# A change to a kernel

A Trainium2 kernel in raw Bass. Each change is traced through the code before it is run; then its result is given, and at the end why.

## The inputs

From the reference program:

~~~python
D_MODEL = 2048
BATCH = 1
SEQ = 1024
DEPTH = 1
D_MIX = D_MODEL
D_CONV = D_MIX // 2
CONV_GROUPS = 8
CONV_WIDTH = 31
D_SSD = D_MIX - D_CONV
SSD_HEAD_DIM = 64
SSD_HEADS = D_SSD // SSD_HEAD_DIM
SSD_GROUPS = 2
SSD_STATE = 128
SSD_CONV_WIDTH = 4
SSD_CHUNK = 128
SSD_XBC = D_SSD + 2 * SSD_GROUPS * SSD_STATE
D_IN_TOTAL = 2 * D_CONV + D_SSD + SSD_XBC + SSD_HEADS
N_EXPERTS = 32
N_EXPERT_GROUPS = 8
EXPERTS_PER_GROUP = N_EXPERTS // N_EXPERT_GROUPS
TOP_K = 2
D_EXPERT = 512
MOE_BLOCK = 128
EPS = 1e-6
kernel_name = "hymba_conformer_ssd_grouped_moe_adaln"
_drawn_inputs = setup_inputs
def setup_inputs(seed: int = 0) -> dict:
    key = jax.random.key(seed)
    ks = jax.random.split(key, 26)
    f32 = jnp.float32
    n = lambda k, s, sc: jax.random.normal(k, s, f32) * sc
    gn = SSD_GROUPS * SSD_STATE
    dt0 = jnp.exp(jax.random.uniform(ks[13], (DEPTH, SSD_HEADS), f32)
                  * (np.log(0.1) - np.log(1e-3)) + np.log(1e-3))
    return {
        "x": n(ks[0], (BATCH, SEQ, D_MODEL), 1.0),
        "c": n(ks[1], (BATCH, D_MODEL), 1.0),
        "w_mod": n(ks[2], (DEPTH, D_MODEL, 6 * D_MODEL), 0.5 * D_MODEL ** -0.5),
        "b_mod": n(ks[3], (DEPTH, 6 * D_MODEL), 0.02),
        "norm1_w": 1.0 + n(ks[4], (DEPTH, D_MODEL), 0.02),
        "w_in": n(ks[5], (DEPTH, D_MODEL, D_IN_TOTAL), D_MODEL ** -0.5),
        "conv_dw_w": n(ks[6], (DEPTH, CONV_WIDTH, D_CONV), CONV_WIDTH ** -0.5),
        "conv_dw_b": n(ks[7], (DEPTH, D_CONV), 0.02),
        "conv_ln_w": 1.0 + n(ks[8], (DEPTH, D_CONV), 0.02),
        "conv_ln_b": n(ks[9], (DEPTH, D_CONV), 0.02),
        "ssd_conv_w": n(ks[10], (DEPTH, SSD_CONV_WIDTH, SSD_XBC), SSD_CONV_WIDTH ** -0.5),
        "ssd_conv_b": n(ks[11], (DEPTH, SSD_XBC), 0.02),
        "a_log": jnp.log(jax.random.uniform(ks[12], (DEPTH, SSD_HEADS), f32, 1.0, 16.0)),
        "dt_bias": dt0 + jnp.log(-jnp.expm1(-dt0)),
        "d_skip": 1.0 + n(ks[14], (DEPTH, SSD_HEADS), 0.02),
        "ssd_norm_w": 1.0 + n(ks[15], (DEPTH, D_SSD), 0.02),
        "w_out": n(ks[16], (DEPTH, D_MIX, D_MODEL), D_MIX ** -0.5),
        "norm2_w": 1.0 + n(ks[17], (DEPTH, D_MODEL), 0.02),
        "w_router": n(ks[18], (D_MODEL, N_EXPERTS), D_MODEL ** -0.5),
        "router_bias": n(ks[19], (N_EXPERTS,), 0.01),
        "w_gate": n(ks[20], (DEPTH, N_EXPERTS, D_MODEL, D_EXPERT), D_MODEL ** -0.5),
        "w_up": n(ks[21], (DEPTH, N_EXPERTS, D_MODEL, D_EXPERT), D_MODEL ** -0.5),
        "w_down": n(ks[22], (DEPTH, N_EXPERTS, D_EXPERT, D_MODEL), D_EXPERT ** -0.5),
        "final_norm_w": 1.0 + n(ks[23], (D_MODEL,), 0.02),
    }
def setup_inputs(seed=0):
    import zlib
    import numpy as np
    out = dict(_drawn_inputs(seed))
    spreads = {}
    factors = {'norm1_w': 3.723,
     'conv_dw_b': 13.842,
     'conv_ln_w': 21.635,
     'conv_ln_b': 23.286,
     'ssd_conv_b': 10.229,
     'd_skip': 51.264,
     'ssd_norm_w': 18.681,
     'final_norm_w': 8.13,
     'norm2_w': 4.422}
    for name, (base, spread) in spreads.items():
        noise = np.random.default_rng([zlib.crc32(name.encode()), seed]).standard_normal(out[name].shape)
        drawn = base * np.exp(spread * noise) if base else spread * noise
        out[name] = __import__('jax').numpy.asarray(drawn.astype(out[name].dtype))
    for name, factor in factors.items():
        out[name] = (out[name] * factor).astype(out[name].dtype)
    return out
~~~

## The kernel

This version passes the check below. Parts that the changes do not touch are left out, as marked.

~~~python
from contextlib import ExitStack
import numpy as np
import concourse.bass as bass
from concourse import mybir
F32 = mybir.dt.float32
U32 = mybir.dt.uint32
I32 = mybir.dt.int32
F32R = mybir.dt.float32r
ALU = mybir.AluOpType
ACT = mybir.ActivationFunctionType
X = mybir.AxisListType.X
ds = bass.ds
P = 128
D = 2048
KT = D // P
SEQ = 1024
TT = SEQ // P
DC = 1024
DS = 1024
CT = DC // P
TAPS = 31
STAPS = 4
XBC = DS + 4 * P
XT = XBC // P
H = 16
HD = 64
COL_G, COL_Z, COL_XBC, COL_DT = DC, 2 * DC, 2 * DC + DS, 2 * DC + DS + XBC
E = 32
G = 8
FE = 512
# ... lines 31 to 37 left out
V_TAP, V_CB, V_LNW, V_LNB, V_STAP, V_SB, V_SNW, V_D, NV = 0, 31, 32, 33, 34, 38, 39, 40, 41
class Order:
    def __init__(self, eng, sem, base=0):
        self.eng, self.sem, self.base, self.n = eng, sem, base, 0
    def __call__(self, ins):
        self.n += 1
        ins.then_inc(self.sem, 1)
        self.eng.wait_ge(self.sem, self.base + self.n)
def hybrid_layer(nc, x, c, w_mod, b_mod, norm1_w, w_in, conv_dw_w, conv_dw_b, conv_ln_w, conv_ln_b,
# ... lines 47 to 49 left out
    w_mod, w_in, w_out = w_mod[0], w_in[0], w_out[0]
# ... lines 51 to 65 left out
    def sem(name):
        assert name not in sems
        sems[name] = nc.alloc_semaphore(name=name)
        return sems[name]
# ... lines 70 to 73 left out
    def sb(stack, name, shape, dt=F32):
        return stack.enter_context(nc.sbuf_tensor(name, shape, dt))
    def row_of(v):
        return v.rearrange("(a n) -> a n", a=1) if len(v.shape) == 1 else v
    def bcast(v, n):
        return row_of(v).broadcast_to((P, n))
    with top:
        ps = top.enter_context(nc.psum_tensor("ps", [P, 8 * 512], F32))
        ident = sb(top, "ident", [P, P])
        ones = sb(top, "ones", [P, P])
# ... lines 84 to 86 left out
        epsc = sb(top, "epsc", [P, 1])
        vecs = sb(top, "vecs", [P, XT, NV])
        dtt = sb(top, "dtt", [P, TT, H])
        da = sb(top, "da", [P, TT, H])
        gw = sb(top, "gw", [P, TT, 2])
        ssqp = sb(top, "ssqp", [P, TT, 4])
        cact = sb(top, "cact", [P, KT])
        ph01 = ExitStack()
        h_at = nc.sbuf_base
        hT = sb(ph01, "hT", [P, KT, SEQ])
# ... lines 97 to 128 stand in the diff
                    pool.memset(ident[:], 0.0).then_inc(s_const, 1)
                    pool.memset(ones[:], 1.0).then_inc(s_const, 1)
                    pool.memset(mean[:], 1.0 / P).then_inc(s_const, 1)
                    pool.memset(tri[:], 1.0).then_inc(s_const, 1)
                    pool.memset(tris[:], 1.0).then_inc(s_const, 1)
                    pool.memset(epsc[:], EPS).then_inc(s_const, 1)
                    pool.memset(vecs[:], 0.0).then_inc(s_const, 1)
                    pool.wait_ge(s_const, 7)
                    pool.affine_select(out=ident[:], in_=ident[:], compare_op=ALU.not_equal, fill=1.0,
                                       base=0, pattern=[[-1, P]], channel_multiplier=1).then_inc(s_const, 1)
                    pool.affine_select(out=tri[:], in_=tri[:], compare_op=ALU.is_ge, fill=0.0,
# ... lines 140 to 304 stand in the diff
                    pool.wait_ge(s_wu[0], 2 * (NA + NB))
                    pool.tensor_copy(wdh, wdt).then_inc(s_wdr, 1)
# ... lines 307 to 312 stand in the diff
                    s = k % 3
                    act.wait_ge(s_w[s], 32 * it + 16 * (k // 3) + 16)
                    act.wait_ge(s_wu[s], 2 * it + k // 3)
                    act.activation(wih[:, s, :, :], wraw_i[:, s, :, :], ACT.Copy).then_inc(s_wr, 1)
                def split_w(dve, k, it):
                    s = k % 3
# ... lines 319 to 332 stand in the diff
                                                     x_[:, t, 512 * h:512 * h + 512],
                                                     start=(t == 0 and n == 0), stop=(t == KT - 1 and n == 2))
                        last.then_inc(s_wu[s], 1)
                def stat(pe, src, done):
                    for h in range(2):
                        last = pe.matmul(ps[:, 3072 + 512 * h:3584 + 512 * h], mean[:], src[:, 512 * h:512 * h + 512],
                                         start=True, stop=True)
                    last.then_inc(done, 1)
                def pe_mean(pe, n):
                    pe.wait_ge(s_conv, n)
                    pe.wait_ge(s_sd, n - 1)
                    stat(pe, acc, s_mean)
                def pe_var(pe, n):
                    pe.wait_ge(s_sq, n)
# ... lines 347 to 354 stand in the diff
                        pe.wait_ge(s_u, it)
                        proj(pe, 1, it)
                        pe_mean(pe, it)
                        pe.wait_ge(s_z, it)
                        proj(pe, 2, it, halves=(0,))
                        pe_var(pe, it)
# ... lines 361 to 364 left out
                    with pe.Fori(1, NB) as it:
                        for r in range(3):
                            pe.wait_ge(s_pad, 3 * it - 2 + r)
# ... lines 368 to 389 left out
                def act_finish(act, n, tile):
                    act.wait_ge(s_nrm, n)
                    act.activation(sq[:], dd[:], ACT.Silu, scale=vecs[:, tile, V_LNW:V_LNW + 1].rearrange("p a b -> p (a b)"),
                                   bias=vecs[:, tile, V_LNB:V_LNB + 1].rearrange("p a b -> p (a b)")).then_inc(s_y, 1)
# ... lines 394 to 409 left out
                def load_mod(act, row):
                    if row < 2 * KT:
                        b, t, m = row // KT, row % KT, row % 4
                        if row >= 4:
                            act.wait_ge(s_wm2u[m], row // 4)
                        act.dma_start(mslot[m], wm2_v[:, t, b * 1024 + 2 * D:(b + 1) * 1024 + 2 * D]).then_inc(s_wm2[m], 16)
                def store_mod(act, b):
                    act.wait_ge(s_wm2u[3], (b + 1) * (KT // 4))
                    act.dma_start(modp_d[b, :, :], macc2[:]).then_inc(s_ms, 16)
                def act_xbc(act, r, it):
                    n = 3 * it + r
                    act.wait_ge(s_cb, n + 1)
                    act.wait_ge(s_xs, 16 * n)
                    act.activation(sg[:], acc[:], ACT.Silu).then_inc(s_xo, 1)
                    act.wait_ge(s_xo, n + 1)
# ... lines 425 to 435 stand in the diff
                        if not first:
                            act_square(act, n)
                        round_w(act, 1, it + 1)
                        if not first:
                            act_sd(act, n)
                        round_w(act, 2, it + 1)
                        act_z(act, it)
                        if not first:
                            act_finish(act, n, ds(it - 1, 1))
                        round_w(act, 3, it + 1)
                        if last:
                            act_pad(act, 0, 0)
                        else:
# ... lines 449 to 458 stand in the diff
                    conv_step(NA - 1, last=True)
                    act.wait_ge(s_zs, 16 * NA)
                    round_w(act, 0, NA + 1)
                    act_square(act, NA)
                    round_w(act, 1, NA + 1)
                    act_sd(act, NA)
                    act_finish(act, NA, ds(NA - 1, 1))
                    act.dma_start(wdt, wi_v[:, :, COL_DT:COL_DT + H], allow_slow_non_contiguous=True).then_inc(s_dtl, 16)
                    act.wait_ge(s_ys, 16 * NA)
# ... lines 468 to 528 left out
                def dve_taps(dve, order, it, k0, k1):
                    for k in range(k0, k1):
# ... lines 531 to 535 left out
                        ins = dve.scalar_tensor_tensor(out=acc[:], in0=u[:, k:k + SEQ], scalar=vcur[:, V_TAP + k:V_TAP + k + 1],
# ... lines 537 to 558 left out
                def dve_mod(dve, row):
# ... lines 560 to 563 left out
                    if t == 0:
                        ins = dve.tensor_scalar(macc2[:], mslot[s], cact[:, t:t + 1], None, ALU.mult)
                    else:
                        ins = dve.scalar_tensor_tensor(out=macc2[:], in0=mslot[s], scalar=cact[:, t:t + 1],
# ... lines 568 to 570 left out
                def dve_xbc(dve, order, r, it):
                    n = 3 * it + r
                    dve.wait_ge(s_pad, n + 1)
                    dve.wait_ge(s_xo, n)
                    order(dve.tensor_scalar(acc[:], xpad[:, 0:SEQ], vcur3[:, r, V_STAP:V_STAP + 1],
                                            vcur3[:, r, V_SB:V_SB + 1], ALU.mult, ALU.add))
                    for k in range(1, STAPS):
                        ins = dve.scalar_tensor_tensor(out=acc[:], in0=xpad[:, k:k + SEQ],
                                                       scalar=vcur3[:, r, V_STAP + k:V_STAP + k + 1],
                                                       in1=acc[:], op0=ALU.mult, op1=ALU.add)
                        if k < STAPS - 1:
                            order(ins)
                    ins.then_inc(s_cb, 1)
                    dve.wait_ge(s_cb, n + 1)
# ... lines 585 to 609 stand in the diff
                        order = Order(dve, o_p1, it * per_it - (per_it - first))
                        dve_conv(dve, order, it)
                        assert order.n == per_it
                    order = Order(dve, o_p1, first + (NA - 1) * per_it)
                    split_w(dve, 0, NA + 1)
                    dve_centre(dve, NA)
# ... lines 616 to 672 left out
        with ExitStack() as st:
# ... lines 674 to 697 left out
            s_xdd, s_dx, s_sp, s_hst = (sem("xdd_ready"), sem("dx_ready"),
# ... lines 699 to 703 left out
            def col(a, j):
# ... lines 705 to 707 left out
            def half(a, g):
                return a[:, 8 * g:8 * g + 8, :]
            with nc.Block() as block:
                @block.sync
                def _(sp):
                    def load(j, b):
                        cols = ds(j * P, P) if not isinstance(j, int) else slice(j * P, (j + 1) * P)
                        sp.dma_start(xc[:, b, :, :], xbc_d[:, :, cols].rearrange("a p n -> p a n")).then_inc(s_ch[b], 16)
                        sp.dma_start(zc[:, b, :, :], zs_d[:, :, cols].rearrange("a p n -> p a n")).then_inc(s_ch[b], 16)
# ... lines 717 to 746 left out
                def pe_outputs(pe, j):
                    pe.wait_ge(s_hst, j)
                    for g in range(2):
                        pe.wait_ge(s_ops[g], j + 1)
                        pe.wait_ge(s_ce[g], j + 1)
                        for h in range(8 * g, 8 * g + 8):
                            q = h // 2
                            dst = ps[:, h * P:(h + 1) * P]
# ... lines 755 to 938 left out
            tmp = sb(st, "tmp", [P, 512])
# ... lines 940 to 959 left out
                def _(sp):
                    for q in range(2):
                        sp.dma_start(slot3[:, q, :], modp_d[q, :, :]).then_inc(s_mp, 16)
                    sp.dma_start(g1row[:], bcast(b_mod[:, 2 * D:3 * D], D)).then_inc(s_mp, 16)
                    with sp.Fori(0, 4) as n:
                        for i, k in enumerate(KORD):
                            sp.lower_val((n * 512 + k * (P * D)) * 4)
                            sp.wait_ge(s_wos[i % 2], 8 * n + max(0, i // 2 - 1))
                            sp.dma_start(wraw_o[:, i % 4, :], wo_v[:, k, ds(n * 512, 512)]).then_inc(s_wo[i % 4], 16)
# ... lines 969 to 1104 left out
            rows = sb(st, "rows", [P, 2, D])
# ... lines 1106 to 1157 left out
                def _(pool):
                    with pool.Fori(0, TT // 2) as i:
                        for b in range(2):
                            pool.lower_val((2 * i + b) * (P * D * 4))
                            pool.wait_ge(s_h2, 2 * i + b + 1)
                            pool.dma_start(h2_d[ds((2 * i + b) * P, P), :], h2c[:, b, :]).then_inc(s_h2s[b], 16)
                    for b in range(2):
                        pool.wait_ge(s_h2s[b], 16 * (TT // 2))
# ... lines 1166 to 1218 left out
        NP, NRAW, NSPL = 12, 6, 4
# ... lines 1220 to 1269 left out
                def _(sp):
                    sp.dma_start(biasr[:], row_of(router_bias).broadcast_to((P, E))).then_inc(s_bi, 16)
                    load_piece(sp, 0, GATE, 0, 0)
                    for m in range(NRAW - 1):
                        load_piece(sp, 0, *STREAM[m], m + 1)
                    sp.wait_ge(s_tab, 1)
                    sp.dma_start(items_d[:, :], itab[:]).then_inc(s_its, 16)
                    sp.dma_start(nitems_d[:, :], nit[0:1, :]).then_inc(s_its, 16)
                    sp.wait_ge(s_its, 32)
                @block.gpsimd
                def _(pool):
                    pool.iota(i128[:], [[1, P]], base=0, channel_multiplier=0).then_inc(s_io, 1)
                    pool.iota(ip[:], [[0, 1]], base=0, channel_multiplier=1).then_inc(s_io, 1)
                    pool.iota(iid[:], [[P, TT], [SEQ, 2]], base=1, channel_multiplier=1).then_inc(s_io, 1)
# ... lines 1284 to 1408 left out
        with ExitStack() as st:
# ... lines 1410 to 1431 left out
            BANK_G, BANK_U, BANK_D, BANK_H, BANK_X = 0, 512, 1024, 3072, 3584
# ... lines 1433 to 1572 left out
                def round_w(act, i, m, last=False):
                    act.wait_ge(s_we[raw(m)], 16 * raw_turn(i, m) + 16)
                    if not (isinstance(i, int) and spl_turn(i, m) == 0):
                        act.wait_ge(s_wu[spl(m)], spl_turn(i, m, last))
                    act.activation(whi[:, spl(m), :], wraw[:, raw(m), :], ACT.Copy).then_inc(s_whi, 1)
# ... lines 1578 to 1619 left out
                def split_w(dve, i, m, last=False):
                    dve.wait_ge(s_whi, i * NP + m + 2 - int(last and m > NEXT_GATE))
                    dve.tensor_tensor(wlo[:, spl(m), :], wraw[:, raw(m), :], whi[:, spl(m), :].bitcast(F32),
                                      ALU.subtract).then_inc(s_wsp[raw(m)], 1)
# ... lines 1624 to 1754 left out
~~~

## The check

Each version is built for the chip and then run in the instruction-level simulator with its race detector on. The run must end, and the outputs must be finite and agree with the reference within bounds. A version can fail by a data race, a semaphore race, a deadlock, NaN or inf, wrong values, a read of memory that it has not written, or a refusal by the build. The simulator fills memory that was never written with NaN and refuses most reads of bytes that still belong to an earlier tile.

## Change 1, to the kernel above

~~~diff
--- before.py
+++ after.py
@@ -97,32 +97,138 @@
         hl = nc.alloc_sbuf_tensor_at("hl", [P, KT, SEQ], F32R, offset=h_at)
         sh1 = sb(ph01, "sh1", [P, KT])
         sc1 = sb(ph01, "sc1", [P, KT])
-        s_const = sem("const_ready")
+        NA, NB = CT, XT // 3
+        ROWS, AHEAD = 3, 4
         with ExitStack() as st:
-            xin = sb(st, "xin", [P, 2, D])
-            junk = sb(st, "junk", [P, D])
-            xn = sb(st, "xn", [P, D])
+            hh_at = nc.sbuf_base
+            hh = sb(st, "hh", [P, KT, SEQ], F32R)
+            wraw_i = sb(st, "wraw_i", [P, 3, 8, P])
+            wih = sb(st, "wih", [P, 3, 8, P], F32R)
+            wil = sb(st, "wil", [P, 3, 8, P], F32R)
+            slot_at = nc.sbuf_base
+            wm2 = sb(st, "wm2", [P, 2, 1024])
+            macc2 = sb(st, "macc2", [P, 1024])
+            sg = sb(st, "sg", [P, SEQ])
+            sq_at = nc.sbuf_base
+            sq = sb(st, "sq", [P, SEQ])
+            acc_at = nc.sbuf_base
+            acc = sb(st, "acc", [P, SEQ])
+            dd = sb(st, "dd", [P, SEQ])
+            u_at = nc.sbuf_base
+            u = sb(st, "u", [P, TAPS - 1 + SEQ])
+            xpad = sb(st, "xpad", [P, STAPS - 1 + SEQ])
+            colv = sb(st, "colv", [P, 3, KT])
+            ccol = sb(st, "ccol", [P, KT])
             ssq = sb(st, "ssq", [P, TT])
             std = sb(st, "std", [P, TT])
             rstd = sb(st, "rstd", [P, TT])
-            wm = sb(st, "wm", [P, 4, 2 * D])
-            macc = sb(st, "macc", [P, 2 * D])
-            ccol = sb(st, "ccol", [P, KT])
-            bcol = sb(st, "bcol", [P, 2, KT])
-            n1col = sb(st, "n1col", [P, KT])
-            vrow = sb(st, "vrow", [V_D, XBC])
             dsk = sb(st, "dsk", [P, H])
-            s_col, s_vrow, s_vz = sem("columns_loaded"), sem("vrow_loaded"), sem("vrow_zeroed")
+            xin = nc.alloc_sbuf_tensor_at("xin", [P, TT, D], F32, offset=hh_at)
+            wmA = nc.alloc_sbuf_tensor_at("wmA", [P, 4, 1024], F32, offset=slot_at)
+            wmB = nc.alloc_sbuf_tensor_at("wmB", [P, 4, 1024], F32, offset=hh_at + 8 * SEQ * 4)
+            maccA = nc.alloc_sbuf_tensor_at("maccA", [P, 2, 1024], F32, offset=u_at)
+            maccB = nc.alloc_sbuf_tensor_at("maccB", [P, 2, 1024], F32, offset=hh_at + 14 * SEQ * 4)
+            junk = nc.alloc_sbuf_tensor_at("junk", [P, D], mybir.dt.bfloat16, offset=sq_at)
+            vrow = nc.alloc_sbuf_tensor_at("vrow", [V_D, XBC], F32, offset=acc_at)
+            mrow = nc.alloc_sbuf_tensor_at("mrow", [3 * KT, P], F32, offset=acc_at + XBC * 4)
+            htmp = (acc, dd, sq)
+            vcur = sb(st, "vcur", [P, NV])
+            vcur3 = sb(st, "vcur3", [P, 3, NV])
+            wdh = wih[:, 0, 0:2, :].rearrange("p a (t h) -> p (a t) h", h=H)
+            wdl = wil[:, 0, 0:2, :].rearrange("p a (t h) -> p (a t) h", h=H)
+            wdt = dd[:, 5 * TT * H:5 * TT * H + KT * H].rearrange("p (t h) -> p t h", h=H)
+            dtb = sb(st, "dtb", [P, H])
+            acol = sb(st, "acol", [P, H])
+            s_const = sem("const_ready")
+            s_cl, s_ml3, s_vrow, s_vz = sem("c_loaded"), sem("mod_rows_loaded"), sem("vrow_loaded"), sem("vrow_zeroed")
             s_cact = sem("c_activated")
-            s_x = [sem(f"x_loaded{b}") for b in range(2)]
-            s_wm = [sem(f"wmod_loaded{q}") for q in range(4)]
-            s_wmfree = [sem(f"wmod_summed{q}") for q in range(4)]
-            s_std, s_sqd, s_xn, s_xtr, s_xev = (sem("x_std"), sem("x_squared"), sem("x_normed"),
-                                                sem("x_transposed"), sem("x_evacuated"))
-            s_macc, s_mcol, s_vtr, o_p0 = (sem("macc_zeroed"), sem("mod_columns"),
-                                           sem("vecs_transposed"), sem("p0_order"))
-            wm_v = w_mod.rearrange("(p t) n -> t p n", t=KT)
+            s_x = [sem(f"x_loaded{j}") for j in range(TT)]
+            s_wm = [sem(f"wmod_loaded{q}") for q in range(8)]
+            s_wmfree = [sem(f"wmod_summed{q}") for q in range(8)]
+            s_std, s_sqd, s_xn, s_xtr, s_xev, s_rst = (sem("x_std"), sem("x_squared"), sem("x_normed"),
+                                                       sem("x_transposed"), sem("x_evacuated"), sem("x_rstd"))
+            s_mcol, s_vtr, s_colv, s_mods = sem("mod_columns"), sem("vecs_transposed"), sem("mod_rows_read"), sem("mods_ready")
+            dx = [dd[:, TT * H * n:TT * H * (n + 1)].rearrange("p (j h) -> p j h", h=H) for n in range(5)]
+            s_w = [sem(f"w_in_loaded{s}") for s in range(3)]
+            s_wr, s_wsp = sem("w_in_rounded"), [sem(f"w_in_split{s}") for s in range(3)]
+            s_wu = [sem(f"w_in_used{s}") for s in range(3)]
+            s_mt, s_mh, s_hlp, s_hld, s_wdr, s_wds = (sem("h_modulated"), sem("h_rounded"), sem("h_split_by_gpsimd"),
+                                                      sem("h_split_by_vector"), sem("w_dt_rounded"), sem("w_dt_split"))
+            mslot = [wm2[:, 0, :], wm2[:, 1, :], sq[:], u[:, TAPS - 1:]]
+            s_wm2 = [sem(f"wmod2_loaded{b}") for b in range(4)]
+            s_wm2u = [sem(f"wmod2_summed{b}") for b in range(4)]
+            s_dtl, s_sig, s_u, s_z, s_conv = (sem("dt_inputs_loaded"), sem("g_sigmoid"), sem("u_ready"),
+                                              sem("z_silu"), sem("conv_done"))
+            s_mean, s_d, s_sq, s_var, s_sd, s_nrm = (sem("mean_done"), sem("centred"), sem("squared"),
+                                                     sem("var_done"), sem("sd_done"), sem("normed"))
+            s_y, s_zs, s_ys, s_ms = sem("conv_out"), sem("z_stored"), sem("y_stored"), sem("modp_stored")
+            s_pad, s_dtc, s_dtt = sem("xbc_padded"), sem("dt_copied"), sem("dt_transposed")
+            s_cb, s_xo, s_xs = sem("xbc_conv_done"), sem("xbc_silu"), sem("xbc_stored")
+            s_pz, s_dtp, s_dx, s_de, o_p1, o_p1b, o_p1c = (sem("pads_zeroed"), sem("dt_projected"), sem("dt_exp_in"),
+                                                    sem("dt_exp_out"), sem("p1a_order"), sem("p1b_order"), sem("p1c_order"))
+            wi_v = w_in.rearrange("(t p) n -> p t n", p=P)
+            wm2_v = w_mod.rearrange("(p t) n -> p t n", t=KT)
+            NPC = 2 * KT
+            def wm_slot(i):
+                return (wmA if i < NPC or i % 8 < 4 else wmB)[:, i % 4, :]
+            def wm_turn(i):
+                if i < NPC:
+                    return i % 4, i // 4
+                m = (i - NPC) % 8
+                return m, (i - NPC) // 8 + (NPC // 4 if m < 4 else 0)
+            def wm_acc(i):
+                return (maccA, maccB)[i // NPC][:, i % 2, :]
+            def by_vector(t):
+                return t >= KT // 2 and t % 2 == 0
+            def split_wait(eng, t):
+                if by_vector(t):
+                    eng.wait_ge(s_hld, (t - KT // 2) // 2 + 1)
+                else:
+                    eng.wait_ge(s_hlp, t + 1 if t < KT // 2 else KT // 2 + (t - KT // 2) // 2 + 1)
             with nc.Block() as block:
+                @block.sync
+                def _(sp):
+                    for j in range(TT):
+                        sp.dma_start(xin[:, j, :], x[j * P:(j + 1) * P, :]).then_inc(s_x[j], 16)
+                    def first(k):
+                        q, r = k // 3, k % 3
+                        if q > 0:
+                            sp.wait_ge(s_wsp[r], 1)
+                        sp.dma_start(wraw_i[:, r, :, :], wi_v[:, 8 * q:8 * q + 8, ds((COL_G, 0, COL_Z)[r], P)]
+                                     ).then_inc(s_w[r], 16)
+                    def mod_piece(i):
+                        m, turn = wm_turn(i)
+                        if turn > 0:
+                            sp.wait_ge(s_wmfree[m], turn)
+                        if i == NPC + 4:
+                            sp.wait_ge(s_xtr, 4 * TT)
+                        col = (i % 2) * D + i // NPC * 1024
+                        sp.dma_start(wm_slot(i), wm2_v[:, i % NPC // 2, col:col + 1024]).then_inc(s_wm[m], 16)
+                    for i in range(2 * NPC):
+                        mod_piece(i)
+                        if i in (NPC // 2, NPC // 2 + 4, NPC // 2 + 8):
+                            first((i - NPC // 2) // 4)
+                    for k in range(3, 6):
+                        first(k)
+                    sp.dma_start(dtb[:], bcast(dt_bias, H)).then_inc(s_dtl, 16)
+                    sp.dma_start(acol[:], bcast(a_log, H)).then_inc(s_dtl, 16)
+                    def load(r, q, col, it):
+                        k = 2 * r + q
+                        if not isinstance(col, int):
+                            sp.lower_val(col * 4)
+                        sp.wait_ge(s_wsp[k % 3], 2 * it + k // 3)
+                        sp.dma_start(wraw_i[:, k % 3, :, :], wi_v[:, 8 * q:8 * q + 8, ds(col, P)]).then_inc(s_w[k % 3], 16)
+                    with sp.Fori(1, NA) as it:
+                        for r, base in enumerate((COL_G, 0, COL_Z)):
+                            for q in range(2):
+                                load(r, q, it * P + base, it)
+                    for r in range(3):
+                        for q in range(2):
+                            load(r, q, COL_XBC + r * P, NA)
+                    with sp.Fori(1, NB) as it:
+                        for r in range(3):
+                            for q in range(2):
+                                load(r, q, it * (3 * P) + (COL_XBC + r * P), it + NA)
                 @block.gpsimd
                 def _(pool):
                     pool.memset(vrow[:], 0.0).then_inc(s_vz, 1)
@@ -140,165 +246,11 @@
                                        base=0, pattern=[[1, P]], channel_multiplier=-1).then_inc(s_const, 1)
                     pool.affine_select(out=tris[:], in_=tris[:], compare_op=ALU.is_gt, fill=0.0,
                                        base=0, pattern=[[1, P]], channel_multiplier=-1).then_inc(s_const, 1)
-                @block.sync
-                def _(sp):
-                    with sp.Fori(0, KT // 4) as i:
-                        for q in range(4):
-                            sp.wait_ge(s_wmfree[q], i)
-                            sp.dma_start(wm[:, q, :], wm_v[ds(4 * i + q, 1), :, 0:2 * D].rearrange("a p n -> (a p) n")
-                                         ).then_inc(s_wm[q], 16)
-                @block.scalar
-                def _(act):
-                    act.dma_start(ccol[:], c.rearrange("a (p t) -> (a p) t", t=KT)).then_inc(s_col, 16)
-                    act.dma_start(bcol[:, 0, :], b_mod[0, 0:D].rearrange("(p t) -> p t", t=KT)).then_inc(s_col, 16)
-                    act.dma_start(bcol[:, 1, :], b_mod[0, D:2 * D].rearrange("(p t) -> p t", t=KT)).then_inc(s_col, 16)
-                    act.dma_start(n1col[:], norm1_w[0].rearrange("(p t) -> p t", t=KT)).then_inc(s_col, 16)
-                    act.wait_ge(s_vz, 1)
-                    rows = [(V_TAP, TAPS, DC, conv_dw_w[0]), (V_CB, 1, DC, conv_dw_b), (V_LNW, 1, DC, conv_ln_w),
-                            (V_LNB, 1, DC, conv_ln_b), (V_STAP, STAPS, XBC, ssd_conv_w[0]), (V_SB, 1, XBC, ssd_conv_b),
-                            (V_SNW, 1, DS, ssd_norm_w)]
-                    for r, n, w, src in rows:
-                        act.dma_start(vrow[r:r + n, 0:w], src).then_inc(s_vrow, 16)
-                    act.dma_start(dsk[:], bcast(d_skip, H)).then_inc(s_vrow, 16)
-                    act.wait_ge(s_col, 64)
-                    act.activation(cact[:], ccol[:], ACT.Silu).then_inc(s_cact, 1)
-                    act.wait_ge(s_const, 10)
-                    with act.Fori(0, TT // 2) as i:
-                        for b in range(2):
-                            act.wait_ge(s_xn, 2 * i)
-                            act.dma_start(xin[:, b, :], x[ds((2 * i + b) * P, P), :]).then_inc(s_x[b], 16)
-                        for b in range(2):
-                            j = 2 * i + b
-                            act.wait_ge(s_x[b], 16 * i + 16)
-                            act.activation(junk[:], xin[:, b, :], ACT.Square,
-                                           accum_out=ssq[:, ds(j, 1)]).then_inc(s_sqd, 1)
-                            act.wait_ge(s_sqd, j + 1)
-                            act.activation(std[:, ds(j, 1)], ssq[:, ds(j, 1)], ACT.Sqrt, bias=epsc[:],
-                                           scale=1.0 / D).then_inc(s_std, 1)
-                            for q in range(4):
-                                act.wait_ge(s_xtr, 4 * j + q + 1)
-                                act.activation(hT[:, 4 * q:4 * q + 4, ds(j * P, P)],
-                                               ps[:, 512 * q:512 * q + 512].rearrange("p (a b) -> p a b", b=P),
-                                               ACT.Copy).then_inc(s_xev, 1)
-                @block.vector
-                def _(dve):
-                    dve.memset(macc[:], 0.0).then_inc(s_macc, 1)
-                    dve.wait_ge(s_macc, 1)
-                    dve.wait_ge(s_cact, 1)
-                    with dve.Fori(0, TT // 2) as i:
-                        order = Order(dve, o_p0, i * 2)
-                        for b in range(2):
-                            j = 2 * i + b
-                            for q in (2 * b, 2 * b + 1):
-                                dve.wait_ge(s_wm[q], 16 * i + 16)
-                                dve.scalar_tensor_tensor(out=macc[:], in0=wm[:, q, :], scalar=cact[:, ds(4 * i + q, 1)],
-                                                         in1=macc[:], op0=ALU.mult, op1=ALU.add).then_inc(s_wmfree[q], 1)
-                                dve.wait_ge(s_wmfree[q], i + 1)
-                            dve.wait_ge(s_std, j + 1)
-                            order(dve.reciprocal(rstd[:, ds(j, 1)], std[:, ds(j, 1)]))
-                            dve.wait_ge(s_xtr, 4 * j)
-                            dve.tensor_scalar(xn[:], xin[:, b, :], rstd[:, ds(j, 1)], None, ALU.mult).then_inc(s_xn, 1)
-                    order = Order(dve, o_p0, TT)
-                    dve.wait_ge(s_vtr, 1)
-                    dve.tensor_copy(vecs[:, :, 0:V_D], ps[:, 2560:2560 + XT * V_D].rearrange("p (a b) -> p a b", b=V_D))
-                    for r in range(2):
-                        dve.tensor_copy(vecs[HD * r:HD * r + HD, 0:CT, V_D],
-                                        dsk[HD * r:HD * r + HD, :].rearrange("p (q r) -> p r q", r=2)[:, r, :])
-                    dve.wait_ge(s_mcol, 1)
-                    order(dve.tensor_tensor(sh1[:], ps[:, 2048:2048 + KT], bcol[:, 0, :], ALU.add))
-                    order(dve.tensor_tensor(sc1[:], ps[:, 2048 + KT:2048 + 2 * KT], bcol[:, 1, :], ALU.add))
-                    order(dve.scalar_tensor_tensor(out=sc1[:], in0=sc1[:], scalar=1.0, in1=n1col[:],
-                                                   op0=ALU.add, op1=ALU.mult))
-                @block.tensor
-                def _(pe):
-                    pe.wait_ge(s_const, 10)
-                    pe.wait_ge(s_vrow, 8 * 16)
-                    for ct in range(XT):
-                        last = pe.transpose(ps[:, 2560 + ct * V_D:2560 + (ct + 1) * V_D],
-                                            vrow[:, ct * P:(ct + 1) * P], ident[0:V_D, 0:V_D])
-                    last.then_inc(s_vtr, 1)
-                    with pe.Fori(0, TT) as j:
-                        pe.wait_ge(s_xn, j + 1)
-                        for q in range(4):
-                            pe.wait_ge(s_xev, 4 * j)
-                            for a in range(4):
-                                t = 4 * q + a
-                                last = pe.transpose(ps[:, t * P:(t + 1) * P],
-                                                    xn[:].rearrange("p (m t) -> p t m", t=KT)[:, t, :], ident[:])
-                            last.then_inc(s_xtr, 1)
-                    pe.wait_ge(s_wmfree[3], KT // 4)
-                    mv = macc[:].rearrange("p (v m t) -> p v t m", v=2, t=KT)
-                    for v in range(2):
-                        for t in range(KT):
-                            last = pe.matmul(ps[:, 2048 + v * KT + t:2049 + v * KT + t], mv[:, v, t, :],
-                                             ones[:, 0:1], start=True, stop=True)
-                    last.then_inc(s_mcol, 1)
-        NA, NB = CT, XT // 3
-        ROWS, AHEAD = 3, 4
-        with ExitStack() as st:
-            hh = sb(st, "hh", [P, KT, SEQ], F32R)
-            wraw_i = sb(st, "wraw_i", [P, 3, 8, P])
-            wih = sb(st, "wih", [P, 3, 8, P], F32R)
-            wil = sb(st, "wil", [P, 3, 8, P], F32R)
-            wm2 = sb(st, "wm2", [P, 2, 1024])
-            macc2 = sb(st, "macc2", [P, 1024])
-            sg = sb(st, "sg", [P, SEQ])
-            u = sb(st, "u", [P, TAPS - 1 + SEQ])
-            acc = sb(st, "acc", [P, SEQ])
-            dd = sb(st, "dd", [P, SEQ])
-            sq = sb(st, "sq", [P, SEQ])
-            xpad = sb(st, "xpad", [P, STAPS - 1 + SEQ])
-            vcur = sb(st, "vcur", [P, NV])
-            vcur3 = sb(st, "vcur3", [P, 3, NV])
-            wdh = wih[:, 0, 0:2, :].rearrange("p a (t h) -> p (a t) h", h=H)
-            wdl = wil[:, 0, 0:2, :].rearrange("p a (t h) -> p (a t) h", h=H)
-            wdt = dd[:, 5 * TT * H:5 * TT * H + KT * H].rearrange("p (t h) -> p t h", h=H)
-            dtb = sb(st, "dtb", [P, H])
-            acol = sb(st, "acol", [P, H])
-            dx = [dd[:, TT * H * n:TT * H * (n + 1)].rearrange("p (j h) -> p j h", h=H) for n in range(5)]
-            s_w = [sem(f"w_in_loaded{s}") for s in range(3)]
-            s_wr, s_wsp = sem("w_in_rounded"), [sem(f"w_in_split{s}") for s in range(3)]
-            s_wu = [sem(f"w_in_used{s}") for s in range(3)]
-            s_mt, s_mh, s_ml, s_wdr, s_wds = (sem("h_modulated"), sem("h_rounded"), sem("h_split"),
-                                              sem("w_dt_rounded"), sem("w_dt_split"))
-            mslot = [wm2[:, 0, :], wm2[:, 1, :], sq[:], u[:, TAPS - 1:]]
-            s_wm2 = [sem(f"wmod2_loaded{b}") for b in range(4)]
-            s_wm2u = [sem(f"wmod2_summed{b}") for b in range(4)]
-            s_dtl, s_sig, s_u, s_z, s_conv = (sem("dt_inputs_loaded"), sem("g_sigmoid"), sem("u_ready"),
-                                              sem("z_silu"), sem("conv_done"))
-            s_mean, s_d, s_sq, s_var, s_sd, s_nrm = (sem("mean_done"), sem("centred"), sem("squared"),
-                                                     sem("var_done"), sem("sd_done"), sem("normed"))
-            s_y, s_zs, s_ys, s_ms = sem("conv_out"), sem("z_stored"), sem("y_stored"), sem("modp_stored")
-            s_pad, s_dtc, s_dtt = sem("xbc_padded"), sem("dt_copied"), sem("dt_transposed")
-            s_cb, s_xo, s_xs = sem("xbc_conv_done"), sem("xbc_silu"), sem("xbc_stored")
-            s_pz, s_dtp, s_dx, s_de, o_p1, o_p1b, o_p1c = (sem("pads_zeroed"), sem("dt_projected"), sem("dt_exp_in"),
-                                                    sem("dt_exp_out"), sem("p1a_order"), sem("p1b_order"), sem("p1c_order"))
-            wi_v = w_in.rearrange("(p t) n -> p t n", t=KT)
-            wm2_v = w_mod.rearrange("(p t) n -> p t n", t=KT)
-            with nc.Block() as block:
-                @block.sync
-                def _(sp):
-                    sp.dma_start(dtb[:], bcast(dt_bias, H)).then_inc(s_dtl, 16)
-                    sp.dma_start(acol[:], bcast(a_log, H)).then_inc(s_dtl, 16)
-                    def load(r, q, col, it):
-                        k = 2 * r + q
-                        if not isinstance(col, int):
-                            sp.lower_val(col * 4)
-                        sp.wait_ge(s_wsp[k % 3], 2 * it + k // 3)
-                        sp.dma_start(wraw_i[:, k % 3, :, :], wi_v[:, 8 * q:8 * q + 8, ds(col, P)]).then_inc(s_w[k % 3], 16)
-                    with sp.Fori(0, NA) as it:
-                        for r, base in enumerate((COL_G, 0, COL_Z)):
-                            for q in range(2):
-                                load(r, q, it * P + base, it)
-                    for r in range(3):
-                        for q in range(2):
-                            load(r, q, COL_XBC + r * P, NA)
-                    with sp.Fori(1, NB) as it:
-                        for r in range(3):
-                            for q in range(2):
-                                load(r, q, it * (3 * P) + (COL_XBC + r * P), it + NA)
-                @block.gpsimd
-                def _(pool):
+                    for t in range(KT):
+                        if not by_vector(t):
+                            pool.wait_ge(s_mh, t + 1)
+                            pool.tensor_tensor(hl[:, t, :], htmp[t % 3][:], hh[:, t, :].bitcast(F32),
+                                               ALU.subtract).then_inc(s_hlp, 1)
                     pool.memset(u[:, 0:TAPS - 1], 0.0).then_inc(s_pz, 1)
                     pool.memset(xpad[:, 0:STAPS - 1], 0.0).then_inc(s_pz, 1)
                     pool.wait_ge(s_dtl, 48)
@@ -307,6 +259,9 @@
                     pool.wait_ge(s_wdr, 1)
                     pool.tensor_tensor(wdl, wdt, wdh.bitcast(F32), ALU.subtract).then_inc(s_wds, 1)
                 def tile_done(eng, r, it):
+                    if isinstance(it, int) and it == 0:
+                        eng.wait_ge(s_wu[r], 2)
+                        return
                     k = 2 * r + 1
                     eng.wait_ge(s_wu[k % 3], 2 * it + k // 3 + 1)
                 def round_w(act, k, it):
@@ -319,14 +274,19 @@
                     dve.wait_ge(s_wr, 6 * it + k + 1)
                     dve.tensor_tensor(wil[:, s, :, :], wraw_i[:, s, :, :], wih[:, s, :, :].bitcast(F32),
                                       ALU.subtract).then_inc(s_wsp[s], 1)
-                def proj(pe, r, it, begin=False, halves=(0, 1)):
+                def proj(pe, r, it, halves=(0, 1)):
                     for q in halves:
                         s = (2 * r + q) % 3
-                        pe.wait_ge(s_wsp[s], 2 * it + (2 * r + q) // 3 + 1)
+                        first = isinstance(it, int) and it == 0
+                        if first:
+                            s = r
+                            pe.wait_ge(s_wsp[s], q + 1)
+                        else:
+                            pe.wait_ge(s_wsp[s], 2 * it + (2 * r + q) // 3 + 1)
                         for k in range(8):
                             t = 8 * q + k
-                            if begin:
-                                pe.wait_ge(s_ml, t + 1)
+                            if first:
+                                split_wait(pe, t)
                             for n, (w, x_) in enumerate(((wih, hh), (wih, hl), (wil, hh))):
                                 for h in range(2):
                                     last = pe.matmul(ps[:, 1024 * r + 512 * h:1024 * r + 512 * h + 512], w[:, s, k, :],
@@ -347,8 +307,39 @@
                     stat(pe, sq, s_var)
                 @block.tensor
                 def _(pe):
-                    for r in range(3):
-                        proj(pe, r, 0, begin=(r == 0))
+                    pe.wait_ge(s_const, 10)
+                    for j in range(TT):
+                        pe.wait_ge(s_xn, j + 1)
+                        for q in range(4):
+                            if j >= 2:
+                                pe.wait_ge(s_xev, 4 * (j - 2) + q + 1)
+                            for a in range(4):
+                                t = 4 * q + a
+                                bank = 2048 * (j % 2) + 512 * q
+                                last = pe.transpose(ps[:, bank + a * P:bank + (a + 1) * P],
+                                                    xin[:, j, t * P:(t + 1) * P], ident[:])
+                            last.then_inc(s_xtr, 1)
+                    pe.wait_ge(s_vrow, 8 * 16)
+                    pe.wait_ge(s_ml3, 48)
+                    pe.wait_ge(s_xev, 4 * TT)
+                    for ct in range(XT):
+                        pe.transpose(ps[:, 3072 + ct * V_D:3072 + (ct + 1) * V_D],
+                                     vrow[:, ct * P:(ct + 1) * P], ident[0:V_D, 0:V_D])
+                    pe.transpose(ps[:, 2048:2048 + 3 * KT], mrow[:], ident[0:3 * KT, 0:3 * KT]).then_inc(s_vtr, 1)
+                    def mod_columns(half):
+                        for i in (2 * NPC - 2, 2 * NPC - 1) if half else (NPC - 2, NPC - 1):
+                            m, turn = wm_turn(i)
+                            pe.wait_ge(s_wmfree[m], turn + 1)
+                        for t in range(KT // 2):
+                            for v in range(2):
+                                at = 3584 + v * KT + half * (KT // 2) + t
+                                last = pe.matmul(ps[:, at:at + 1], (maccA, maccB)[half][:, v, t * P:(t + 1) * P],
+                                                 ones[:, 0:1], start=True, stop=True)
+                        last.then_inc(s_mcol, 1)
+                    for q in range(2):
+                        mod_columns(q)
+                        for r in range(3):
+                            proj(pe, r, 0, halves=(q,))
                     def three(it):
                         pe.wait_ge(s_sig, it)
                         proj(pe, 0, it)
@@ -425,11 +416,46 @@
                     act.dma_start(xbc_d[n, :, :], sg[:]).then_inc(s_xs, 16)
                 @block.scalar
                 def _(act):
+                    act.dma_start(ccol[:], c.rearrange("a (p t) -> (a p) t", t=KT)).then_inc(s_cl, 16)
+                    for n, src in enumerate((b_mod[0, 0:D], b_mod[0, D:2 * D], norm1_w[0])):
+                        act.dma_start(mrow[n * KT:(n + 1) * KT, :], src.rearrange("(t p) -> t p", p=P)).then_inc(s_ml3, 16)
+                    act.wait_ge(s_vz, 1)
+                    rows = [(V_TAP, TAPS, DC, conv_dw_w[0]), (V_CB, 1, DC, conv_dw_b), (V_LNW, 1, DC, conv_ln_w),
+                            (V_LNB, 1, DC, conv_ln_b), (V_STAP, STAPS, XBC, ssd_conv_w[0]), (V_SB, 1, XBC, ssd_conv_b),
+                            (V_SNW, 1, DS, ssd_norm_w)]
+                    for r, n, w, src in rows:
+                        act.dma_start(vrow[r:r + n, 0:w], src).then_inc(s_vrow, 16)
+                    act.dma_start(dsk[:], bcast(d_skip, H)).then_inc(s_vrow, 16)
+                    act.wait_ge(s_cl, 16)
+                    act.activation(cact[:], ccol[:], ACT.Silu).then_inc(s_cact, 1)
+                    act.wait_ge(s_const, 10)
+                    for g in range(2):
+                        for j in range(4 * g, 4 * g + 4):
+                            act.wait_ge(s_x[j], 16)
+                            if j > 0:
+                                act.wait_ge(s_sqd, j)
+                            act.activation(junk[:], xin[:, j, :], ACT.Square, accum_out=ssq[:, j:j + 1]).then_inc(s_sqd, 1)
+                        act.wait_ge(s_sqd, 4 * g + 4)
+                        act.activation(std[:, 4 * g:4 * g + 4], ssq[:, 4 * g:4 * g + 4], ACT.Sqrt, bias=epsc[:],
+                                       scale=1.0 / D).then_inc(s_std, 1)
+                    for j in range(TT):
+                        for q in range(4):
+                            act.wait_ge(s_xtr, 4 * j + q + 1)
+                            bank = 2048 * (j % 2) + 512 * q
+                            act.activation(hT[:, 4 * q:4 * q + 4, j * P:(j + 1) * P],
+                                           ps[:, bank:bank + 512].rearrange("p (a b) -> p a b", b=P),
+                                           ACT.Copy).then_inc(s_xev, 1)
                     for k in range(3):
                         round_w(act, k, 0)
-                    for t in range(KT):
+                    def round_h(t):
                         act.wait_ge(s_mt, t + 1)
-                        act.activation(hh[:, t, :], (acc, dd)[t % 2][:], ACT.Copy).then_inc(s_mh, 1)
+                        act.activation(hh[:, t, :], htmp[t % 3][:], ACT.Copy).then_inc(s_mh, 1)
+                    for t in range(KT // 2):
+                        round_h(t)
+                    for k in range(3, 6):
+                        round_w(act, k, 0)
+                    for t in range(KT // 2, KT):
+                        round_h(t)
                     def conv_step(it, first=False, last=False):
                         n = it
                         round_w(act, 0, it + 1)
@@ -449,10 +475,7 @@
                             act_gates(act, it + 1)
                         round_w(act, 4, it + 1)
                         round_w(act, 5, it + 1)
-                    round_w(act, 3, 0)
                     act_gates(act, 0)
-                    round_w(act, 4, 0)
-                    round_w(act, 5, 0)
                     conv_step(0, first=True)
                     with act.Fori(1, NA - 1) as it:
                         conv_step(it)
@@ -585,25 +608,77 @@
                 @block.vector
                 def _(dve):
                     per_it = TAPS + 1
+                    def norm_x(g):
+                        dve.wait_ge(s_std, g + 1)
+                        dve.reciprocal(rstd[:, 4 * g:4 * g + 4], std[:, 4 * g:4 * g + 4]).then_inc(s_rst, 1)
+                        dve.wait_ge(s_rst, g + 1)
+                        for j in range(4 * g, 4 * g + 4):
+                            dve.tensor_scalar(xin[:, j, :], xin[:, j, :], rstd[:, j:j + 1], None, ALU.mult).then_inc(s_xn, 1)
+                    def mod_piece(i):
+                        m, turn = wm_turn(i)
+                        t = i % NPC // 2
+                        dve.wait_ge(s_wm[m], 16 * turn + 16)
+                        if t == 0:
+                            ins = dve.tensor_scalar(wm_acc(i), wm_slot(i), cact[:, 0:1], None, ALU.mult)
+                        else:
+                            before, turns = wm_turn(i - 2)
+                            dve.wait_ge(s_wmfree[before], turns + 1)
+                            ins = dve.scalar_tensor_tensor(out=wm_acc(i), in0=wm_slot(i), scalar=cact[:, t:t + 1],
+                                                           in1=wm_acc(i), op0=ALU.mult, op1=ALU.add)
+                        ins.then_inc(s_wmfree[m], 1)
+                    def mods(half):
+                        cols = slice(half * (KT // 2), (half + 1) * (KT // 2))
+                        dve.wait_ge(s_mcol, half + 1)
+                        for v, dst in enumerate((sh1, sc1)):
+                            ins = dve.tensor_tensor(dst[:, cols], ps[:, 3584 + v * KT + cols.start:3584 + v * KT + cols.stop],
+                                                    colv[:, v, cols], ALU.add)
+                            ins.then_inc(s_mods, 1)
+                        dve.wait_ge(s_mods, 3 * half + 2)
+                        dve.scalar_tensor_tensor(out=sc1[:, cols], in0=sc1[:, cols], scalar=1.0, in1=colv[:, 2, cols],
+                                                 op0=ALU.add, op1=ALU.mult).then_inc(s_mods, 1)
+                        dve.wait_ge(s_mods, 3 * half + 3)
+                    def modulate(t):
+                        if t >= 3:
+                            split_wait(dve, t - 3)
+                        dve.tensor_scalar(htmp[t % 3][:], hT[:, t, :], sc1[:, t:t + 1], sh1[:, t:t + 1],
+                                          ALU.mult, ALU.add).then_inc(s_mt, 1)
+                    def split_h(t):
+                        dve.wait_ge(s_mh, t + 1)
+                        dve.tensor_tensor(hl[:, t, :], htmp[t % 3][:], hh[:, t, :].bitcast(F32), ALU.subtract).then_inc(s_hld, 1)
+                    norm_x(0)
+                    norm_x(1)
+                    dve.wait_ge(s_cact, 1)
+                    for i in range(NPC):
+                        mod_piece(i)
                     for k in range(3):
                         split_w(dve, k, 0)
-                    for t in range(KT):
-                        tmp = (acc, dd)[t % 2]
-                        if t >= 2:
-                            dve.wait_ge(s_ml, t - 1)
-                        dve.tensor_scalar(tmp[:], hT[:, t, :], sc1[:, t:t + 1], sh1[:, t:t + 1],
-                                          ALU.mult, ALU.add).then_inc(s_mt, 1)
-                        if t >= 1:
-                            dve.wait_ge(s_mh, t)
-                            dve.tensor_tensor(hl[:, t - 1, :], (acc, dd)[(t - 1) % 2][:], hh[:, t - 1, :].bitcast(F32),
-                                              ALU.subtract).then_inc(s_ml, 1)
-                    dve.wait_ge(s_mh, KT)
-                    dve.tensor_tensor(hl[:, KT - 1, :], dd[:], hh[:, KT - 1, :].bitcast(F32), ALU.subtract).then_inc(s_ml, 1)
-                    dve.wait_ge(s_ml, KT)
+                    dve.wait_ge(s_vtr, 1)
+                    dve.tensor_copy(vecs[:, :, 0:V_D], ps[:, 3072:3072 + XT * V_D].rearrange("p (a b) -> p a b", b=V_D))
+                    for r in range(2):
+                        dve.tensor_copy(vecs[HD * r:HD * r + HD, 0:CT, V_D],
+                                        dsk[HD * r:HD * r + HD, :].rearrange("p (q r) -> p r q", r=2)[:, r, :])
+                    dve.tensor_copy(colv[:].rearrange("p v t -> p (v t)"), ps[:, 2048:2048 + 3 * KT]).then_inc(s_colv, 1)
+                    dve.wait_ge(s_colv, 1)
+                    dve.wait_ge(s_xtr, 4 * TT)
+                    mod_piece(NPC)
+                    mod_piece(NPC + 1)
+                    mods(0)
+                    for t in range(KT // 2):
+                        modulate(t)
+                        mod_piece(NPC + 2 + t)
+                    for i in range(NPC + 2 + KT // 2, 2 * NPC):
+                        mod_piece(i)
+                    for k in range(3, 6):
+                        split_w(dve, k, 0)
+                    mods(1)
+                    for t in range(KT // 2, KT):
+                        modulate(t)
+                        if by_vector(t - 1):
+                            split_h(t - 1)
+                    for t in range(KT - 3, KT):
+                        split_wait(dve, t)
                     dve.wait_ge(s_pz, 2)
                     order = Order(dve, o_p1)
-                    for k in range(3, 6):
-                        split_w(dve, k, 0)
                     dve_conv(dve, order, 0, first=True)
                     first = order.n
                     with dve.Fori(1, NA) as it:
~~~

### Trace

1. Hunks in order.
 - Hunk 1: the first phase's allocations and block are merged into the projection phase. `xin`, `wmB` and `maccB` lie over `hh`; `wmA` over `wm2/macc2/sg`; `maccA` over `u/xpad`; `junk` over `sq`; `vrow/mrow` over `acc/dd`. `wi_v` becomes `(t p)`. New sync stream; semaphores `s_x[8]`, `s_wm[8]`, `s_wmfree[8]`, `s_hlp`, `s_hld`, `s_mods`, `s_colv`, `s_rst`.
 - Hunk 2: the old block goes, and gpsimd takes 12 splits into `hl`.
 - Hunks 3-4: `tile_done` and `proj` get an it=0 form.
 - Hunk 5: tensor prologue, banks 0-7.
 - Hunks 6-7: scalar prologue, with the early `round_w(3..5, 0)`.
 - Hunk 8: vector prologue.

2. Overlay sizes. `hh` is 65536 bytes, and `xin` is 8*2048*4 = 65536. `wmB` is 16384 at byte 32768, which is hh tiles 8-11 (xin j=4,5). `maccB` is 8192 at tile 14 (xin j=7). `wmA` is 16384 = 8192+4096+4096. `maccA` is 8192, against u 4216 + xpad 4108 = 8324. `junk` is 4096 in bf16. `vrow` 6144 + `mrow` 512 stays below 8192. All stay inside.

3. Space, in bytes. Constants and top: 2560 (five 128-wide tiles, taking the three unseen lines as `mean`, `tri`, `tris`) + 32 + 1968 + 512 + 512 + 64 + 128 + 64 = 5840. `hT`, `sh1`, `sc1`: 65664. `hh` 65536. Weights 36864. wm2/macc2/sg 16384. Three 4096s: 12288. u+xpad 8324. vcur/vcur3/dtb/acol 784. New small tiles: 192+64+96+64 = 416. The total is 212100, about 120 more with padding. The SBUF page of the Trainium skill gives about 208 KiB usable, 212992. It fits, narrowly.

4. Weight-piece slots, NPC=32. Pieces 0..31 use m=i%4, turns 0..7. Piece 32: m=0, turn 8, waits `s_wmfree[0]`>=8, met by piece 28. Piece 36: m=4, turn 0, first `wmB` slot; `if i == NPC + 4: sp.wait_ge(s_xtr, 4 * TT)` puts it after every transpose of xin. Piece 40: m=0, turn 9. Piece 63: m=7, turn 3. The vector wait 16*turn+16 matches each time: piece 40 needs 160, its tenth load. One load per semaphore is in flight, because the next waits for the sum. The DMA page's warning about shared counts does not bite; `s_vrow` and `s_ml3` are awaited only at full totals.

5. Does `maccB` overwrite xin 7 early? Vector waits `s_xtr` 32 before `mod_piece(NPC)`. Does an accumulate read stale sums? `mod_piece` waits on piece i-2's `s_wmfree`, the writer of that half. Piece t=0 writes without reading. Closed.

6. Normalisation. Square of j writes `junk` after `s_sqd`>=j. The sqrt of group g waits `s_sqd`=4g+4. The vector reciprocal waits `s_std`, then `s_rst`, and scales xin in place with exact overlap. PE waits `s_xn` j+1. At j=2, q=0 it waits `s_xev`>=1, the evacuation of j=0, q=0 from that same bank. At j=7, q=3 it waits 24. ACT waits 4j+q+1. No bank is shared by PE and ACT at once.

7. PSUM after the transposes. PE waits `s_xev` 32. Vectors go to 3072..3552 (12*40), in bank 6; `mrow` to 2048..2096, bank 4; mod columns to bank 7. Could projection r=2 write bank 4 before vector copies `colv`? `proj(2,0,halves=(0,))` calls `split_wait`, which needs gpsimd, hence `s_mh`, hence `s_mt` from `modulate`, issued after the wait on `s_colv`. Closed. `mod_columns(1)` writes bank 7 only after half-0 projections, which need `modulate(7)`, behind `mods(0)` and its `s_mods` waits. Projection groups in banks 0-5 stay open across it; the PSUM page says a first matmul clears bits only in its own bank, so they keep accumulating.

8. Channel order. Columns of half h, block t, are channels (8h+t)*128+p. The mrow rows are `(t p)`, the xin transposes take `t*P:(t+1)*P`, and `w_in` uses `(t p)`, `wdt` included. `c` and `wm2_v` both use `(p t)` for the contraction. Consistent.

9. Temporaries. `modulate(0)` overwrites `vrow` after `s_vtr`. `modulate(t)` waits for split t-3. Gpsimd counts: t=7 gives 8, t=9 gives 9, t=15 gives 8+3+1=12, and 8+4 are issued. Vector splits 8, 10, 12, 14 follow modulates 9, 11, 13, 15, so `modulate(11)` waits `s_hld` 1, already issued. The closing waits cover 13, 14, 15 before `acc` is reused. `hl[t]` replaces `hT[t]` only after `s_mh` t+1, after that tile's single read.

10. Does `round_h` write hh over live data? Tiles 0-7 cover xin 0-3, finished by `s_xtr` 32. Tiles 8-11 (`wmB`) and 14-15 (`maccB`) follow `mods(1)`, which waits `s_mcol` 2; PE raises that after waiting for the final sums and reading `maccB`. Gpsimd clears the heads of `u` and `xpad` after `s_mh` 16, so `maccA` is finished.

11. Deadlock? ACT `round_w(3,0)` waits `s_w[0]`>=32 and `s_wu[0]`>=1. The load comes from sync after piece 63 and `s_wsp[0]`>=1. The use comes from PE half 0, needing splits 0-7, all fed by `round_h(0..7)` issued earlier on ACT. Vector reaches piece 63 needing only splits up to t=4 (`modulate(7)`). Sync's loads at i=16, 20, 24 feed `round_w(0..2)`. Vector `split_w(3..5)` then waits `s_wr` 4..6. PE's second half waits `s_wsp`=2. Every wait has an earlier supplier; no cycle.

12. Handover to it=1. In the first form s=r and each `s_wu[s]` receives two increments, the same total as the general form. `round_w(0,1)` waits `s_wu[0]`>=2 and `s_w[0]`>=48; sync's load waits `s_wsp[0]`>=2. `tile_done(r,0)` waits `s_wu[r]`>=2, the second half of tile r. The totals join.

13. Later overlays. `load_mod` may fill `sq` and `u`, and its calls are in left-out lines. All ACT work after `round_h(15)` is behind every weight piece, so `wm2` is safe. For `sq`, slot 14's split also precedes `s_wu[r]`=2, which `tile_done` awaits. The unseen call site is not judged.

14. Legality. Gpsimd subtraction reads SBUF only and writes F32R, as the kernel's `wdl` line has it do. `mrow` has 48 partitions with a 48x48 identity. `accum_out` stays fp32 though `junk` is bf16. The semaphore total cannot be formed from what is printed.

15. Weighing. No fault is met in the printed code. The riskiest accesses are `wmB` and `maccB` over xin and later hh, closed by the `s_xtr` 32 waits and by `mods(1)` on `s_mcol` 2. Residual risk lies in the narrow space total and the semaphore count. The forecast is a pass.

Verdict before the run: it passes the check (chance of passing: 80 in 100).

### Result

The version passed the check. It also gave the right result on a Trainium2 chip.

## Why change 1 passed

A near version failed with a data race:

~~~text
PsumBankConflict: PSUM bank conflict (core 0): PE WRITE(ps) and the earlier DVE READ(ps) both use PSUM bank 7, partitions 0-31, and nothing orders them: the earlier instruction is DVE instruction #49 and engine PE is only synchronized with DVE instructions through #42.
Prior Instruction I-2630 : DVE TensorCopy out=[dt.float32@colv_set:[[48, 128], [1, 48]]] in=[dt.float32@ps_set+3712:[[4096, 128], [1, 48]]]  update:S[mod_rows_read]++1
[cut]
~~~

From that version to this one:

~~~diff
--- before.py
+++ after.py
@@ -326,5 +326,5 @@
                         pe.transpose(ps[:, 3072 + ct * V_D:3072 + (ct + 1) * V_D],
                                      vrow[:, ct * P:(ct + 1) * P], ident[0:V_D, 0:V_D])
-                    pe.transpose(ps[:, 3712:3712 + 3 * KT], mrow[:], ident[0:3 * KT, 0:3 * KT]).then_inc(s_vtr, 1)
+                    pe.transpose(ps[:, 2048:2048 + 3 * KT], mrow[:], ident[0:3 * KT, 0:3 * KT]).then_inc(s_vtr, 1)
                     def mod_columns(half):
                         for i in (2 * NPC - 2, 2 * NPC - 1) if half else (NPC - 2, NPC - 1):
@@ -658,5 +658,5 @@
                         dve.tensor_copy(vecs[HD * r:HD * r + HD, 0:CT, V_D],
                                         dsk[HD * r:HD * r + HD, :].rearrange("p (q r) -> p r q", r=2)[:, r, :])
-                    dve.tensor_copy(colv[:].rearrange("p v t -> p (v t)"), ps[:, 3712:3712 + 3 * KT]).then_inc(s_colv, 1)
+                    dve.tensor_copy(colv[:].rearrange("p v t -> p (v t)"), ps[:, 2048:2048 + 3 * KT]).then_inc(s_colv, 1)
                     dve.wait_ge(s_colv, 1)
                     dve.wait_ge(s_xtr, 4 * TT)
~~~

The easiest break was PSUM reuse between the prologue and `mod_columns(0)`. PE starts that function after waiting on `s_wmfree` for `NPC - 2, NPC - 1`, the last pieces of the first half. Vector issues seven more instructions after them: three `split_w`, the `vecs` copy, two `dsk` copies and the `colv` copy.

The count fits the message. Two reciprocals, eight scalings and 32 pieces make 42, the point through which PE is synchronized; the `colv` copy is #49. In the near version it read from 3712, bank 7, where `mod_columns` writes from 3584. No PE wait covered that read, hence the conflict. The message gives the reader; the writing PE instruction is cut, likely a `mod_columns(0)` matmul.

Here both lines use `2048:2048 + 3 * KT`, bank 4, and `vecs` is read from bank 6. The next PE write to bank 4 is `proj(2, 0)`, behind `split_wait(pe, t)`: split, `s_mh`, `s_mt`, and a `modulate` that Vector issues after `dve.wait_ge(s_colv, 1)`.

The deciding rule, that two engines need an order per bank and not per address, is in the message and on the Trainium skill's PSUM page, which gives bank × 32-partition quadrant.

The trace in hindsight. The forecast was right. Step 7 decided it: it put `mrow` in bank 4, the vectors in bank 6 and the mod columns in bank 7, and closed the bank 4 reuse through `split_wait`, `s_mh`, `s_mt` and `s_colv`. It did not spell out that `mod_columns(0)` runs unordered beside the `colv` read, which only the bank split makes safe.

The space sum is 212100, piece 40 needs 160, and the gpsimd count at t=15 is 12.

Step 3 assumed that three left-out lines hold `mean`, `tri` and `tris`, and its padding of about 120 is a guess; the build settles the fit. Step 13 rested on left-out `load_mod` calls and step 14 left the semaphore total open; the pass settles both for this version.

To carry over. When prologue results are moved into PSUM beside later matmuls, list for each bank the last Vector read and the next PE write, and check that the PE wait covers that read itself and not just an earlier Vector instruction.
